# A change to a kernel

A Trainium2 kernel in raw Bass. Each change is traced through the code before it is run; then its result is given, and at the end why.

## The inputs

From the reference program:

~~~python
D_MODEL = 1024
BATCH = 1
SEQ = 1024
DEPTH = 2
N_META = 16
CHUNK = 64
NORM_EPS = 1e-6
GLA_HEADS = 4
GLA_DK = D_MODEL // (2 * GLA_HEADS)
GLA_DV = D_MODEL // GLA_HEADS
GLA_GATE_RANK = 16
GLA_GATE_NORMALIZER = 16.0
GLA_QK = GLA_HEADS * GLA_DK
GLA_V = GLA_HEADS * GLA_DV
GLA_IN = 2 * GLA_QK + 2 * GLA_V + GLA_GATE_RANK
GDN_HEADS = 8
GDN_DK = D_MODEL // GDN_HEADS
GDN_DV = 2 * GDN_DK
GDN_QK = GDN_HEADS * GDN_DK
GDN_V = GDN_HEADS * GDN_DV
GDN_IN = 2 * GDN_QK + 2 * GDN_V + 2 * GDN_HEADS
CONV_WIDTH = 4
N_GLA = (DEPTH + 1) // 2
N_GDN = DEPTH // 2
kernel_name = 'hybrid_gla_gdn_meta'
_drawn_inputs = setup_inputs
def setup_inputs(seed: int = 0) -> dict:
    key = jax.random.key(seed)
    ks = jax.random.split(key, 20)
    f32 = jnp.float32
    def nrm(k, shape, scale):
        return jax.random.normal(k, shape, f32) * scale
    x = nrm(ks[0], (BATCH, SEQ, D_MODEL), 1.0)
    meta_tokens = nrm(ks[1], (N_META, D_MODEL), 1.0)
    gla_norm = 1.0 + nrm(ks[2], (N_GLA, D_MODEL), 0.02)
    gla_w_in = nrm(ks[3], (N_GLA, D_MODEL, GLA_IN), D_MODEL ** -0.5)
    gla_w_gk = nrm(ks[4], (N_GLA, GLA_GATE_RANK, GLA_QK), GLA_GATE_RANK ** -0.5)
    gla_b_gk = nrm(ks[5], (N_GLA, GLA_QK), 0.02)
    gla_head_norm = 1.0 + nrm(ks[6], (N_GLA, GLA_DV), 0.02)
    gla_w_out = nrm(ks[7], (N_GLA, GLA_V, D_MODEL), GLA_V ** -0.5)
    gdn_norm = 1.0 + nrm(ks[8], (N_GDN, D_MODEL), 0.02)
    gdn_w_in = nrm(ks[9], (N_GDN, D_MODEL, GDN_IN), D_MODEL ** -0.5)
    gdn_conv_w = nrm(ks[10], (N_GDN, CONV_WIDTH, 2 * GDN_QK + GDN_V), CONV_WIDTH ** -0.5)
    a_init = jax.random.uniform(ks[11], (N_GDN, GDN_HEADS), f32, 1.0, 16.0)
    gdn_a_log = jnp.log(a_init)
    dt = jnp.exp(jax.random.uniform(ks[12], (N_GDN, GDN_HEADS), f32, math.log(1e-3), math.log(1e-1)))
    gdn_dt_bias = dt + jnp.log(-jnp.expm1(-dt))
    gdn_head_norm = 1.0 + nrm(ks[13], (N_GDN, GDN_DV), 0.02)
    gdn_w_out = nrm(ks[14], (N_GDN, GDN_V, D_MODEL), GDN_V ** -0.5)
    final_norm = 1.0 + nrm(ks[15], (D_MODEL,), 0.02)
    return {'x': x, 'meta_tokens': meta_tokens,
            'gla_norm': gla_norm, 'gla_w_in': gla_w_in, 'gla_w_gk': gla_w_gk, 'gla_b_gk': gla_b_gk,
            'gla_head_norm': gla_head_norm, 'gla_w_out': gla_w_out,
            'gdn_norm': gdn_norm, 'gdn_w_in': gdn_w_in, 'gdn_conv_w': gdn_conv_w, 'gdn_a_log': gdn_a_log,
            'gdn_dt_bias': gdn_dt_bias, 'gdn_head_norm': gdn_head_norm, 'gdn_w_out': gdn_w_out,
            'final_norm': final_norm}
def setup_inputs(seed=0):
    import zlib
    import numpy as np
    out = dict(_drawn_inputs(seed))
    spreads = {}
    factors = {'gla_b_gk': 8.0,
     'gla_head_norm': 4.598,
     'gdn_norm': 4.056,
     'gdn_head_norm': 5.749,
     'final_norm': 2.866}
    for name, (base, spread) in spreads.items():
        noise = np.random.default_rng([zlib.crc32(name.encode()), seed]).standard_normal(out[name].shape)
        drawn = base * np.exp(spread * noise) if base else spread * noise
        out[name] = jnp.asarray(drawn.astype(out[name].dtype))
    for name, factor in factors.items():
        out[name] = (out[name] * factor).astype(out[name].dtype)
    return out
~~~

## The kernel

This version passes the check below. Parts that the changes do not touch are left out, as marked.

~~~python
from contextlib import ExitStack
import math
import numpy as np
import concourse.bass as bass
from concourse import mybir
from concourse.alu_op_type import AluOpType as ALU
F32 = mybir.dt.float32
F32R = mybir.dt.float32r
I32 = mybir.dt.int32
ACT = mybir.ActivationFunctionType
AX = mybir.AxisListType
P = 128
D = 1024
KT = D // P
SEQ = 1024
# ... lines 16 to 18 left out
TP = P + SEQ
NT = TP // P
# ... lines 21 to 23 left out
GH, GDK, GDV = 4, 128, 256
GRANK = 16
GQK, GV = GH * GDK, GH * GDV
NH, NDK, NDV = 8, 128, 256
# ... lines 28 to 54 left out
def wait(eng, sem, value):
    if isinstance(value, int) and value <= 0:
        return
    eng.wait_ge(sem, value)
def waits_apart(eng, carrier, *waits):
    for s, v in waits:
        wait(eng, s, v)
# ... lines 62 to 66 left out
def store_tokens(sp, dst, tok, col, width, done):
    sp.dma_start(dst[PAD:P, ds(col, P)], tok[0:NMETA, 0, :]).then_inc(done, 16)
    sp.dma_start(dst[P:TP, ds(col, P)].rearrange("(t p) c -> p t c", p=P), tok[:, 1:NT, :]).then_inc(done, 16)
def gla_in(nc, S, T, x, meta, norm_w, w_in, w_gk, b_gk, head_norm):
# ... lines 71 to 78 left out
    with ExitStack() as ctx:
# ... lines 80 to 88 left out
        before, behind = (sb(n, [P, GH, NC2]) for n in ("fq", "fk"))
# ... lines 90 to 96 left out
        X = [Eb[:, :, :].rearrange("p h n -> p (h n)")[:, j * D:(j + 1) * D] for j in range(NX)]
# ... lines 98 to 109 left out
        bank = [ctx.enter_context(nc.psum_tensor(f"ai_p{b}", [P, ZW], F32)) for b in range(8)]
# ... lines 111 to 126 left out
        def lo_ready(eng, q):
            if q < KT and q % 2:
                wait(eng, S("ai_wlo_v"), q // 2 + 1)
            else:
                wait(eng, S("ai_wlo"), q // 2 + 1 if q < KT else q - KT // 2 + 1)
        def used(eng, q):
            if q % KT == KT - 1:
                eng.wait_ge(S("ai_mm"), (q // KT + 1) * NT)
            else:
                eng.wait_ge(S("ai_wused"), q // KT * (KT - 1) + q % KT + 1)
        @block.sync
        def _(sp):
# ... lines 139 to 184 left out
            def store_k(h):
                sp.wait_ge(S("ai_kfree"), 6 * h + 6)
                sp.dma_start(T.gla_qk[h, 1, :, PAD:TP], kT).then_inc(S("ai_k_out"), 16)
                sp.wait_ge(S("ai_kx"), h + 1)
                sp.dma_start(T.gla_kx[h, :, 1:, :], kx[:, :, :]).then_inc(S("ai_kx_out"), 16)
            def store_q(h):
                sp.wait_ge(S("ai_qfree"), 3 * h + 3)
                sp.dma_start(T.gla_qk[h, 0, :, PAD:TP], qT).then_inc(S("ai_q_out"), 16)
# ... lines 193 to 195 left out
                sp.dma_start(T.gla_qk[h, 2, :, PAD:TP], qB).then_inc(S("ai_qb_out"), 16)
# ... lines 197 to 243 left out
        def _(act):
# ... lines 245 to 255 left out
            def split(q):
# ... lines 257 to 259 left out
                act.activation(hi[:, q % NR, :], st[:, q % NST, :], ACT.Copy).then_inc(S("ai_whi"), 1)
            def split_tile(n):
# ... lines 262 to 266 left out
                act.activation(tile_of(hi, n % 4), st_tile(n), ACT.Copy).then_inc(S("ai_thi"), 1)
# ... lines 268 to 275 left out
            def gate_low():
                act.wait_ge(S("ai_low"), 1)
                for b, (s, m) in enumerate(SPANS):
                    act.activation(gl[:, s:s + m], bank[4 + b][32:32 + GRANK, 0:m], ACT.Copy).then_inc(S("ai_low1"), 1)
# ... lines 280 to 297 left out
            def first_chunks(h):
                act.wait_ge(S("ai_kfree"), 6 * h + 3)
                wait(act, S("ai_kx_out"), 16 * h)
                act.activation(kx[:, :, :], chunks(oT)[:, 0::2, :], ACT.Copy).then_inc(S("ai_kx"), 1)
# ... lines 302 to 322 left out
            act.activation(gw[:, :, 0:32], gst[:, :, 0:32], ACT.Copy).then_inc(S("ai_gwhi"), 1)
# ... lines 324 to 408 left out
        def _(dve):
# ... lines 410 to 415 left out
            def low(t):
# ... lines 417 to 431 left out
            def gate_abs(h):
# ... lines 433 to 442 left out
                dve.tensor_tensor(ax, ax, mn, ALU.subtract).then_inc(S("ai_abs"), 1)
            def gate_sums(h):
                ax, mn, bt = Eout[:, h, :], Enb[:, h, :], Eb[:, h, :]
                dve.wait_ge(S("ai_ln"), h + 1)
                dve.tensor_tensor(mn, mn, ax, ALU.subtract).then_inc(S("ai_log"), 1)
# ... lines 448 to 450 left out
                dve.tensor_tensor(ax[:, 0:NMETA], bc(bt[:, NMETA - 1:NMETA], [P, NMETA]), bt[:, 0:NMETA],
                                  ALU.subtract).then_inc(S("ai_left"), 1)
                real = chunks(bt)
                dve.tensor_tensor(chunks(ax), bc(real[:, :, C - 1:C], [P, SEQ // C, C]), real, ALU.subtract)\
# ... lines 455 to 468 left out
            def epi_k(h):
# ... lines 470 to 473 left out
                for dst, gate in ((oT, Eout), (kT, Enb)):
                    for b, (s, m) in enumerate(SPANS):
                        dve.tensor_tensor(dst[:, s:s + m], bank[b][:, 0:m], gate[:, h, s:s + m], ALU.mult)\
                           .then_inc(S("ai_kfree"), 1)
            def epi_q(h):
# ... lines 479 to 482 left out
                for b, (s, m) in enumerate(SPANS):
# ... lines 484 to 497 left out
            low(0)
            split_lo(1)
            low(1)
# ... lines 501 to 505 left out
            low(2)
            for t in range(3, NT):
                if t + 1 < NT:
                    scale(t + 1)
                low(t)
# ... lines 511 to 530 left out
        def _(pe):
# ... lines 532 to 546 left out
            def unit(g, u):
                free_banks(g, u)
                for kt in range(KT):
# ... lines 550 to 553 left out
                    for i, t in enumerate(UNITS[u]):
                        if g == 0 and kt == 0:
                            pe.wait_ge(S("ai_lo"), 2 * t + 2)
                        k = slice(t * P, (t + 1) * P)
                        for e, (h_, w_) in enumerate(((T.hn_hi, hi), (T.hn_hi, lo), (T.hn_lo, hi))):
# ... lines 559 to 565 left out
            def gate_low():
                pe.wait_ge(S("ai_gwlo"), 1)
                pe.wait_ge(S("ai_lo"), 2 * NT)
                for kt in range(KT):
                    for m_, w_, h_ in ((48, gw, T.hn_hi), (GRANK, gw, T.hn_lo)):
                        for b, (s, m) in enumerate(SPANS):
                            mm = pe.matmul(bank[4 + b][0:m_, 0:m], w_[:, kt, 0:m_], h_[:, kt, PAD + s:PAD + s + m],
                                           start=(kt == 0 and m_ == 48), stop=(kt == KT - 1 and m_ == GRANK), skip_group_check=True)
                mm.then_inc(S("ai_low"), 1)
            def logits(h):
# ... lines 576 to 579 left out
                for b, (s, m) in enumerate(SPANS):
# ... lines 581 to 597 left out
            def tile(n):
# ... lines 599 to 607 left out
                for kt in range(KT):
                    for e, (w_, h_) in enumerate(((w_hi, T.hn_hi), (w_hi, T.hn_lo), (w_lo, T.hn_hi))):
                        for b, (s, m) in enumerate(SPANS):
# ... lines 611 to 634 left out
                tile(n)
            tr_k(GH - 1, 2)
class Step:
    def __init__(self, t, j, n):
        self.t, self.j, self.n = t, j, n
    def back(self):
        return Step(self.t - 1, 1 - self.j, self.n if self.j else self.n - 1)
def over_steps(eng, body, tail, between=None):
    body(Step(0, 0, 0), False, False)
    body(Step(1, 1, 0), True, False)
    with eng.Fori(0, (NT - 3) // 2) as i:
        body(Step(i * 2 + 2, 0, i + 1), True, True)
        body(Step(i * 2 + 3, 1, i + 1), True, True)
    last = NT - 1
    if between:
        between()
    body(Step(last, 0, last // 2), True, True)
    tail(Step(last, 0, last // 2))
def split_w_out(nc, S, T, tag, w_out, whi, wlo, stage):
# ... lines 654 to 660 left out
    def hi(act, ks):
        for k in ks:
            act.wait_ge(S(f"{tag}_w_in{k % NS}"), 16 * (k // NS + 1))
            act.activation(whi[:, k, :], stage[k % NS], ACT.Copy).then_inc(S(f"{tag}_whi"), 1)
    def lo(pool, ks):
        for k in ks:
            pool.wait_ge(S(f"{tag}_w_in{k % NS}"), 16 * (k // NS + 1))
            pool.wait_ge(S(f"{tag}_whi"), k + 1)
            pool.tensor_tensor(wlo[:, k, :], stage[k % NS], whi[:, k, :].bitcast(F32), ALU.subtract)\
                .then_inc(S(f"{tag}_wlo"), 1)
    return load, hi, lo
def gla_scan(nc, S, T, A, H, bank, w_out, x, meta, next_norm):
    with ExitStack() as ctx:
        ctx.enter_context(nc.sbuf_tensor("as_all", [P, ARENA - A_DEC], F32))
        low, mid, high_ = A.row(A_DEC), A.row(LATE + KT * P), A.row(LATE + 7200)
        whi = low.take([P, KT, D], F32R)
        wlo = low.take([P, KT, D], F32R)
        qk = [low.take([P, GH, 3, P]), A.at(LATE + 5664, [P, GH, 3, P])]
        kx = [low.take([P, GH, C]), high_.take([P, GH, C])]
        ko = [low.take([P, GH, P]), A.at(LATE + 5152, [P, GH, P])]
        v = [low.take([P, GH, GDV]), A.at(LATE, [P, GH, GDV])]
        z = [low.take([P, GH, GDV]), A.at(LATE + 4128, [P, GH, GDV])]
        at = low.take([P, GH, P])
        sums = low.take([P, 2 * GH + 2])
        decs = low.take([P, GH, 1])
        assert low.end <= LATE
        hres = [mid.take([P, D]), mid.take([P, D])]
        St = mid.take([P, GH, GDV])
        assert mid.end <= LATE + 4128
# ... lines 690 to 694 left out
        assert high_.end <= ARENA
        ss, rs = sums[:, 0:GH], sums[:, GH:2 * GH]
        ss2, rs2 = sums[:, 2 * GH:2 * GH + 1], sums[:, 2 * GH + 1:2 * GH + 2]
        pO, pU = (bank[:, b:b + 2, :].rearrange("p a (h v) -> p (a h) v", v=GDV) for b in (0, 3))
        pA, pT = (bank[:, b, :].rearrange("p (h x) -> p h x", x=P) for b in (2, 5))
        pY = bank[:, 6:8, :]
        parts = [pT, pA]
        w_load, w_hi, w_lo = split_w_out(nc, S, T, "as", w_out, whi, wlo, [hn[:, :], hres[1][:, :], nw[:, :]])
        block = ctx.enter_context(nc.Block())
        NLOAD = 5
        W_FIRST, W_REST = range(3), range(3, KT)
        def is_last(s):
            return isinstance(s.t, int) and s.t == NT - 1
        @block.sync
        def _(sp):
            def load(s):
                t, j = s.t, s.j
                sem = S(f"as_in{j}")
                wait(sp, S("as_o"), t - 1)
# ... lines 714 to 718 left out
                sp.dma_start(ko[j][:, :, :].rearrange("p h d -> p (h d)"), T.gla_ko[ds(t * P, P), :]).then_inc(sem, 16)
                sp.dma_start(v[j][:, :, :].rearrange("p h d -> p (h d)"), T.gla_v[ds(t * P, P), :]).then_inc(sem, 16)
                sp.dma_start(z[j][:, :, :].rearrange("p h d -> p (h d)"), T.gla_z[ds(t * P, P), :]).then_inc(sem, 16)
            def load_residual(s):
                t, j = s.t, s.j
                sem = S(f"as_in_res{j}")
                if isinstance(t, int) and t == 0:
# ... lines 726 to 737 left out
            load(Step(0, 0, 0))
            w_load(sp, range(2 * len(W_FIRST)))
            load(Step(1, 1, 0))
            sp.wait_ge(S("as_hzero"), 1)
            load_residual(Step(0, 0, 0))
# ... lines 743 to 745 left out
            load_residual(Step(1, 1, 0))
            with sp.Fori(0, (NT - 3) // 2) as i:
                turn(Step(i * 2, 0, i), Step(i * 2 + 2, 0, i + 1))
                turn(Step(i * 2 + 1, 1, i), Step(i * 2 + 3, 1, i + 1))
            turn(Step(NT - 3, 0, (NT - 3) // 2), Step(NT - 1, 0, (NT - 1) // 2))
            sp.wait_ge(S("as_o"), NT - 1)
            sp.wait_ge(S("as_og"), GH * (NT - 1))
            H.load_weights(sp)
            store(Step(NT - 2, 1, (NT - 2) // 2))
            sp.wait_ge(S("as_y"), 2 * NT)
            H.load_small(sp)
            store(Step(NT - 1, 0, (NT - 1) // 2))
            sp.wait_ge(S("as_h1_out"), 16 * NT)
        @block.tensor
        def _(pe):
            pe.wait_ge(S("as_zero"), 1)
            def arrived(s):
                wait(pe, S(f"as_in{s.j}"), s.n * (16 * NLOAD) + 16 * NLOAD)
            def outer(s):
                wait(pe, S("as_su"), s.t * 4)
                for h in range(GH):
                    mm = pe.matmul(pU[:, h, :], ko[s.j][:, h, :], v[s.j][:, h, :], start=True, stop=True)
                mm.then_inc(S("as_u"), 1)
            def scores(s):
                q0, q1 = slice(0, C), slice(C, P)
                for h in range(GH):
                    for r in (q0, q1):
                        pe.matmul(pA[r, h, r], qk[s.j][:, h, 1, r], qk[s.j][:, h, 0, r], start=True, stop=True)
                for h in range(GH):
                    mm = pe.matmul(pA[q0, h, q1], kx[s.j][:, h, :], qk[s.j][:, h, 0, q1], start=True, stop=True)
                mm.then_inc(S("as_a"), 1)
            def transposes(src, name, s, before):
                for b in range(2):
                    wait(pe, *before(b))
                    for c in range(4):
                        kt = 4 * b + c
                        mm = pe.transpose(parts[b][:, c, :], src[:, kt * P:(kt + 1) * P], T.eye)
                    mm.then_inc(S(name), 1)
            def scan(s, has2):
                arrived(s)
                if not is_last(s):
                    outer(s)
                wait(pe, S("as_otlo"), s.t * 2)
                if isinstance(s.t, int) and s.t == 0:
                    pe.wait_ge(S("as_init"), 2)
                scores(s)
                wait(pe, S("as_og"), s.t * 4)
                wait(pe, S("as_su"), s.t * 4)
                for h in range(GH):
                    mm = pe.matmul(pO[:, h, :], qk[s.j][:, h, 2, :], St[:, h, :], start=(h % 2 == 0), stop=False,
                              skip_group_check=True)
                mm.then_inc(S("as_inter"), 1)
                wait(pe, S("as_at"), s.t + 1)
                for h in range(GH):
                    mm = pe.matmul(pO[:, h, :], at[:, h, :], v[s.j][:, h, :], start=False, stop=True,
                                   skip_group_check=True)
                mm.then_inc(S("as_o"), 1)
                if has2:
                    norm_out(s.back().back(), s)
            def norm_out(s2, s):
                wait(pe, S("as_hn"), s2.t + 1)
                ogs = hn[:, :]
                for b in range(2):
                    if b == 1 and s is not None:
                        wait(pe, S("as_at"), s.t + 1)
# ... lines 811 to 829 left out
            def outputs(s, has2):
# ... lines 831 to 833 left out
                for b in range(2):
                    if b == 1:
                        wait(pe, S("as_at"), s.t + 1)
# ... lines 837 to 858 left out
        def _(dve):
            dve.memset(at[:, :, :], 0.0).then_inc(S("as_init"), 1)
# ... lines 861 to 863 left out
            def update(s):
# ... lines 865 to 868 left out
                for h in range(GH):
                    dve.scalar_tensor_tensor(St[:, h, :], St[:, h, :], decs[:, h, 0:1],
                                             pU[:, h, :], ALU.mult, ALU.add).then_inc(S("as_su"), 1)
            def low(dst, hi, t, name, pre):
                for b in range(2):
                    wait(dve, S(f"as_{pre}hi"), t * 2 + b + 1)
                    dve.tensor_tensor(dst(b), parts[b][:, :, :], hi(b).bitcast(F32), ALU.subtract)\
                       .then_inc(S(f"as_{pre}lo"), 1)
            def norm_low(s):
                low(lambda b: T.hn_lo[:, 4 * b:4 * b + 4, ds(s.t * P, P)],
                    lambda b: T.hn_hi[:, 4 * b:4 * b + 4, ds(s.t * P, P)], s.t, "hn", "hn")
# ... lines 880 to 892 left out
            def body(s, has1, has2):
                if not is_last(s):
                    wait(dve, S("as_su"), s.t * 4)
                    dve.tensor_tensor(decs[:, :, :], T.dec[:, :, ds(s.t * 2, 1)], T.dec[:, :, ds(s.t * 2 + 1, 1)],
                                      ALU.mult).then_inc(S("as_dec"), 1)
                waits_apart(dve, T.dve_carrier,
                            (S("as_a"), s.t + 1),
                            (S("as_o"), s.t))
                dve.copy_predicated(at[:, :, :], bc(T.causal.bitcast(I32), [P, GH, P]), pA[:, :, :])\
                   .then_inc(S("as_at"), 1)
                if not is_last(s):
                    update(s)
                if has2:
                    norm_low(s.back().back())
                wait(dve, S("as_rs"), s.t + 1)
                wait(dve, S("as_in%d" % s.j), s.n * (16 * NLOAD) + 16 * NLOAD)
                wait(dve, S("as_oT"), s.t * 2)
                for h in range(GH):
                    dve.scalar_tensor_tensor(og[:, h, :], pO[:, h, :], rs[:, h:h + 1], z[s.j][:, h, :],
# ... lines 912 to 914 left out
                low(lambda b: oT_lo[:, 4 * b:4 * b + 4, :], lambda b: oT_hi[:, 4 * b:4 * b + 4, :], s.t, "ot", "ot")
# ... lines 916 to 918 left out
                norm_low(s.back())
                residual(s)
                normed(s)
                norm_low(s)
            over_steps(dve, body, tail)
        @block.scalar
        def _(act):
            w_hi(act, W_FIRST)
            def high(dst, s, name):
                for b in range(2):
                    wait(act, S(name), s.t * 2 + b + 1)
                    act.activation(dst(b), parts[b][:, :, :], ACT.Copy)\
                       .then_inc(S("as_othi" if name == "as_oT" else "as_hnhi"), 1)
            def norm_high(s):
                high(lambda b: T.hn_hi[:, 4 * b:4 * b + 4, ds(s.t * P, P)], s, "as_hnT")
            def squares2(s):
                wait(act, S("as_h1"), s.t * 2 + 2)
                wait(act, S("as_mean2"), s.t)
                wait(act, S("as_hnT"), s.t * 2)
                act.activation(hn[:, :], hres[s.j][:, :], ACT.Square, accum_out=ss2[:, :]).then_inc(S("as_ss2"), 1)
            def body(s, has1, has2):
                wait(act, S("as_o"), s.t + 1)
                wait(act, S("as_mean"), s.t)
                for h in range(GH):
                    wait(act, S("as_ss"), s.t * 4 + h)
                    act.activation(og[:, h, :], pO[:, h, :], ACT.Square, accum_out=ss[:, h:h + 1])\
                       .then_inc(S("as_ss"), 1)
                if has2:
                    norm_high(s.back().back())
                wait(act, S("as_y"), s.t * 2)
                high(lambda b: oT_hi[:, 4 * b:4 * b + 4, :], s, "as_oT")
                if has1:
                    squares2(s.back())
# ... lines 952 to 959 left out
        def _(pool):
# ... lines 961 to 969 left out
                pool.tensor_tensor(dst[:, :], dst[:, :], bc(T.minus_half[:, 0:1], list(dst.shape)), ALU.pow)\
                    .then_inc(S(out), 1)
            def rs_h1(s):
                rsqrt(rs2, ss2, D, s.t, (S("as_ss2"), s.t + 1), "as_mean2", "as_rs2", (S("as_hn"), s.t))
            def body(s, has1, has2):
                rsqrt(rs, ss, GDV, s.t, (S("as_ss"), s.t * 4 + 4), "as_mean", "as_rs", (S("as_og"), s.t * 4))
                if has1:
                    rs_h1(s.back())
                else:
                    w_lo(pool, W_REST)
            def tail(s):
                rs_h1(s)
            def between():
                pool.wait_ge(S("as_o"), NT - 1)
                H.zero(pool)
                H.low(pool)
# ... lines 986 to 1005 left out
def blocks(flat, stride, size, s):
    x = 2 * s * (stride + 1)
    v = flat[:, 0:size // (2 * s) * x].rearrange("p (m x) -> p m x", x=x)
    def at(first):
        return v[:, :, first:first + s * stride].rearrange("p m (a c) -> p m a c", c=stride)[:, :, :, 0:s]
    return at(0), at(s), at(s * stride + s), at(s * stride)
def invert(dve, sem, flat, stride, size, ct, tt, tmp):
    step = 0
    s = 2
    while 2 * s <= size:
        A, X, Cb, _ = blocks(flat, stride, size, s)
        pairs = size // (2 * s)
        np_ = flat.shape[0]
        if s <= 8:
# ... lines 1020 to 1034 left out
            for l in range(s):
                wait(dve, sem, step)
                dve.tensor_tensor(one if l else out, bc(A[:, :, :, l:l + 1], form), bc(acc[:, :, l:l + 1, :], form),
# ... lines 1038 to 1047 left out
        else:
# ... lines 1049 to 1070 left out
            for m in range(pairs):
                ttm = tt[:, m * s * s:(m + 1) * s * s].rearrange("p (o b a) -> p o b a", o=1, a=s)
                for r0 in range(0, s, g):
                    n = s - r0
                    prod = tmp[:, 0:g * s * n].rearrange("p (c b a) -> p c b a", b=s, a=n)
                    a_ = A[:, m, r0:r0 + g, r0:s].rearrange("p c (o a) -> p c o a", o=1)
                    wait(dve, sem, step)
                    dve.tensor_tensor(prod, bc(a_, [np_, g, s, n]), bc(ttm[:, :, :, r0:s], [np_, g, s, n]),
# ... lines 1079 to 1087 left out
class Arena:
    def __init__(self, nc, base):
        self.nc, self.base, self.made = nc, base, 0
    def at(self, offset, shape, dt=F32):
        self.made += 1
        return self.nc.alloc_sbuf_tensor_at(f"gdn{self.made}", shape, dt, offset=self.base + 4 * offset)
    def row(self, offset):
        def take(shape, dt=F32):
            at = row.end
            row.end = at + -(-math.prod(shape[1:]) // 8) * 8
            return self.at(at, shape, dt)
        row = Tensors()
        row.end, row.take = offset, take
        return row
FRONT, LATE, ARENA = 4192, 21360, 33976
AL_AT = FRONT + C * (2 * C + 1) + C * (C + 1) + 2 * 1024 + 128
A_DEC = GH * 2 * NT
A0 = 32
GW = A0 + NH
def gdn_ahead(E, A, w_in, a_log, dt_bias, conv_w):
# ... lines 1108 to 1111 left out
    st = A.at(LATE, [P, KT, P])
    hi = A.at(LATE + 4128, [P, KT, P], F32R)
    lo = A.at(LATE + 6176, [P, KT, P], F32R)
    g_hi = A.at(LATE + 5152, [P, KT, GW], F32R)
    g_st = A.at(LATE + 5152 + KT * GW, [P, KT, GW])
    g_lo = A.at(LATE + 5152 + 2 * KT * GW, [P, KT, GW], F32R)
    sc = A.at(FRONT, [P, 5 * L + CONV * P])
    H.al, H.dt = (A.at(AL_AT + 8 * n, [NH, 1]) for n in range(2))
# ... lines 1120 to 1131 left out
    def high(act):
        act.wait_ge(E("gd_w_in"), 16)
        act.activation(hi[:, :, :], st[:, :, :], ACT.Copy).then_inc(E("gd_hi"), 1)
        act.wait_ge(E("gd_gw_in"), 32)
        act.activation(g_hi[:, :, :], g_st[:, :, :], ACT.Copy).then_inc(E("gd_hi"), 1)
    def zero(pool):
        pool.memset(g_st[:, :, :], 0.0).then_inc(E("gd_zero"), 1)
    def low(pool):
        for n, (l_, s_, h_) in enumerate(((lo, st, hi), (g_lo, g_st, g_hi))):
            pool.wait_ge(E("gd_hi"), n + 1)
            pool.tensor_tensor(l_[:, :, :], s_[:, :, :], h_[:, :, :].bitcast(F32), ALU.subtract).then_inc(E("gd_lo"), 1)
    def product(pe, n, kt, e, b):
        w = ((hi, hi, lo), (g_hi, g_hi, g_lo))[n][e]
        x = (H.hn_hi, H.hn_lo, H.hn_hi)[e]
# ... lines 1146 to 1155 left out
    H.load_weights, H.load_small, H.high, H.zero, H.low = load_weights, load_small, high, zero, low
    H.product, H.products = product, products
    return H
def gdn_in(S, E, T, A, H, bank, w_in):
# ... lines 1160 to 1167 left out
    if True:
        early, late = A.row(FRONT), A.row(LATE)
# ... lines 1170 to 1175 left out
        x_at = late.end
# ... lines 1177 to 1222 left out
        def z_stored(eng, k):
            if k < G3 * TT:
                eng.wait_ge(S(f"ni_z_out{k % 4}"), 16 * (k // 4 + 1))
            else:
                eng.wait_ge(S(f"ni_zl_out{k % 2}"), 16 * ((k - G3 * TT) // 2 + 1))
# ... lines 1228 to 1557 left out
        def z_used(eng, p_):
            if p_ % KT == KT - 1:
                eng.wait_ge(S("ni_zdone"), (p_ // KT + 1) * TT)
            else:
                eng.wait_ge(S("ni_zmm"), p_ // KT * (KT - 1) + p_ % KT + 1)
        def scalar(act):
            def split_hi(n):
                act.wait_ge(S(f"ni_w_in{n % 2}"), 16 * (n // 2))
                wait(act, S("ni_mm"), n - 1)
                act.activation(hi[n % 2][:, :, :], st[n % 2][:, :, :], ACT.Copy).then_inc(S("ni_whi"), 1)
            def z_hi(p_):
# ... lines 1569 to 1576 left out
                act.activation(z_half(hi, p_), z_half(st, p_), ACT.Copy).then_inc(S("ni_zhi"), 1)
# ... lines 1578 to 1596 left out
            def scores_out(h, b):
                act.wait_ge(S("ni_sct"), 3 * h + b + 1)
                if b < 2:
                    wait(act, S(f"ni_sc_out{b}"), 32 * h)
                    act.activation(stg[b], (trA, trB)[b][:, :, :], ACT.Copy).then_inc(S("ni_sce"), 1)
                else:
                    act.activation(stgm[:, h, :], trA[0:NMETA, 0, 0:NMETA], ACT.Copy).then_inc(S("ni_sce"), 1)
# ... lines 1604 to 1639 left out
            def window(n):
# ... lines 1641 to 1660 left out
                if n == v_tile(0):
                    act.wait_ge(S("ni_sst"), 1)
                    act.activation(sst[:, :], trA[0:NH * TT, 0, :], ACT.Copy).then_inc(S("ni_sse"), 1)
# ... lines 1664 to 1694 left out
        def gpsimd(pool):
            def split_lo(n):
                pool.wait_ge(S("ni_whi"), n - 1)
                pool.tensor_tensor(lo[n % 2][:, :, :], st[n % 2][:, :, :], hi[n % 2][:, :, :].bitcast(F32),
                                   ALU.subtract).then_inc(S("ni_wlo"), 1)
            def z_lo(p_):
                pool.wait_ge(S("ni_zhi"), p_ + 1)
                pool.tensor_tensor(z_half(lo, p_), z_half(st, p_), z_half(hi, p_).bitcast(F32),
                                   ALU.subtract).then_inc(S("ni_zlo"), 1)
# ... lines 1704 to 1709 left out
        def vector(dve):
# ... lines 1711 to 1734 left out
            def gate_logs():
# ... lines 1736 to 1745 left out
                dve.tensor_tensor(ax, mx, ax, ALU.subtract).then_inc(S("ni_abs"), 1)
# ... lines 1747 to 1757 left out
            def distances():
# ... lines 1759 to 1769 left out
                dve.tensor_tensor(m_drows, bc(m_g[:, 0, :].rearrange("p (j o) -> p j o", o=1), form),
                                  bc(m_g[:, 0:1, :], form), ALU.subtract).then_inc(S("ni_dd"), 1)
# ... lines 1772 to 1780 left out
            def exponents():
# ... lines 1782 to 1789 left out
                for w, src in enumerate((0, 1, 0)):
                    dve.tensor_tensor(ex[:, w, :], gs[:, 0, :], ln[:, src, :], ALU.subtract).then_inc(S("ni_expo"), 1)
                dve.wait_ge(S("ni_last"), 2)
                dve.tensor_tensor(kd[:, 1, :], kd[:, 0, :], ln[:, 0, :], ALU.subtract).then_inc(S("ni_expo"), 1)
                dve.tensor_tensor(kd[:, 0, :], kd[:, 0, :], ln[:, 0, :], ALU.subtract).then_inc(S("ni_expo"), 1)
                dve.tensor_tensor(m_kd[:, :], m_kd[:, :], m_ln[:, :], ALU.subtract).then_inc(S("ni_expo"), 1)
# ... lines 1796 to 1810 left out
            def systems():
                dve.wait_ge(S("ni_exps"), 9)
                for n, s in enumerate((1, 2, 4, 8, 16)):
                    low = blocks(dm, C, C, s)[3]
                    dve.memset(low, 0.0).then_inc(S("ni_dlow"), 1)
# ... lines 1816 to 1917 left out
def gdn_scan(S, T, A, bank, F, w_out, head_norm, out_norm, out):
# ... lines 1919 to 1923 left out
    if True:
# ... lines 1925 to 1933 left out
        behind.end = ahead.end
# ... lines 1935 to 1966 left out
        def lo_made(eng, kk):
            if on_pool(kk):
                eng.wait_ge(S("ns_wlo_p"), kk // 2)
            else:
                eng.wait_ge(S("ns_wlo"), 1 if kk == 0 else (kk + 1) // 2 + 1)
        pK, pQ = (bank[:, 2 * p:2 * p + 2, :].rearrange("p a (b v) -> p (a b) v", v=NDV) for p in range(2))
# ... lines 1973 to 1976 left out
        def tokens(eng, dst, src, row, n, rows, sem):
            for p in range(2):
                eng.dma_start(dst[rows[p], :, :].rearrange("t h d -> t (h d)"),
# ... lines 1980 to 2087 left out
        def tensor(pe):
            def pairs():
                for hp in range(HP):
                    for p in range(2):
                        yield hp, p, value_half(hp, p)
            def quarters():
                for hp in (0, 2, 1, 3):
                    for p in range(2):
                        yield hp, p, value_half(hp, p)
            def out_project(t):
# ... lines 2098 to 2102 left out
                for kk in range(KO):
# ... lines 2104 to 2107 left out
                    for e, (o, w_) in enumerate(((oT_hi, whi), (oT_hi, wlo), (oT_lo, whi))):
# ... lines 2109 to 2124 left out
            def meta(fill):
                pe.wait_ge(S("ni_zev"), F.tiles + 2)
                pe.wait_ge(S("ns_in_m"), 96)
                for hp, p, q in pairs():
                    mm = pe.matmul(pK[RM[q], hp, :], um[RM[p], hp, :], vm[RM[p], hp, :], start=(hp % 2 == 0),
                                   stop=True, skip_group_check=True)
# ... lines 2131 to 2134 left out
                for rnd in range(2):
                    for a in range(2):
                        for p in range(2):
                            hp = 2 * rnd + a
                            mm = pe.matmul(pS[rnd][p][:, a, :], ktm[RM[p], hp, :], vn[RM[p], hp, :], start=True, stop=True)
# ... lines 2140 to 2145 left out
            def chunk(m, fill):
# ... lines 2147 to 2151 left out
                for hp, p, q in pairs():
                    hd = 2 * hp + p
                    pe.matmul(pK[R[p], hp, :], kq[m % 2][:, hd, p, :], St[:, hd, :], start=(hp % 2 == 0), stop=True,
                              skip_group_check=True)
                    mm = pe.matmul(pQ[R[1 - p], hp, :], kq[m % 2][:, hd, 1 - p, :], St[:, hd, :], start=(hp % 2 == 0),
                                   stop=False, skip_group_check=True)
                mm.then_inc(S("ns_x"), 1)
                if j == 0 and m >= 2:
                    outputs(m - 1)
                fill(after_x)
                pe.wait_ge(S(f"ns_in_ua{m % 2}"), 96 * (m // 2 + 1))
                pe.wait_ge(S("ns_r"), m + 1)
                for hp, p, q in quarters():
                    mm = pe.matmul(pK[R[q], hp, :], ua[m % 2][R[p], hp, 0, :], v[R[p], hp, :],
                                   start=(hp % 2 == 0), stop=True, skip_group_check=True)
                mm.then_inc(S("ns_v"), 1)
                fill(after_v)
                pe.wait_ge(S("ns_vn0"), m + 1)
                pe.wait_ge(S("ns_vn1"), m + 1)
                for hp, p, q in quarters():
                    mm = pe.matmul(pQ[R[1 - p], hp, :], ua[m % 2][R[q], hp, 1, :], vn[R[q], hp, :], start=False,
                                   stop=True, skip_group_check=True)
# ... lines 2174 to 2181 left out
                for rnd in range(2):
                    for a in range(2):
                        for p in range(2):
                            hp = 2 * rnd + a
                            mm = pe.matmul(pS[rnd][p][:, a, :], kt[m % 2][R[p], hp, :], vn[R[p], hp, :], start=True, stop=True)
# ... lines 2187 to 2192 left out
            def fill(k):
                for _ in range(k):
                    next(stream, None)
# ... lines 2196 to 2205 left out
        def scalar(act):
# ... lines 2207 to 2211 left out
            def high(m):
                half = m % 2
                for b in range(2):
                    act.wait_ge(S("ns_oT"), 2 * m + b + 1)
                    act.activation(oT_hi[:, 8 * b:8 * b + 8, half * C:half * C + C], pT[b], ACT.Copy)\
# ... lines 2217 to 2225 left out
            def split(kk):
# ... lines 2227 to 2229 left out
                act.activation(w_row(kk)[0], raw, ACT.Copy, scale=hnw[:, k:k + 1]).then_inc(S("ns_whi"), 1)
                if on_pool(kk):
                    act.wait_ge(S("ns_whi"), kk + 1)
                    act.activation(raw, raw, ACT.Copy, scale=hnw[:, k:k + 1]).then_inc(S("ns_wsc"), 1)
# ... lines 2234 to 2242 left out
            def chunk(m):
# ... lines 2244 to 2252 left out
                act.activation(vn[:, 0:2, :], pK[:, 0:2, :], ACT.Copy).then_inc(S("ns_vn0"), 1)
# ... lines 2254 to 2261 left out
                for hp in range(HP):
                    act.activation(scrap[:, 2 * hp:2 * hp + 2, :], pQ[:, hp, :].rearrange("p (a b) -> p a b", b=P),
                                   ACT.Square, accum_out=ss[:, hp:hp + 1]).then_inc(S("ns_ss"), 1)
# ... lines 2265 to 2269 left out
            act.activation(vn[RM[0], :, :], pK[RM[0], :, :], ACT.Copy).then_inc(S("ns_mvn"), 1)
# ... lines 2271 to 2276 left out
        def vector(dve):
            def lo(m):
                half = m % 2
                for b in range(2):
                    dve.wait_ge(S("ns_othi"), 2 * m + b + 1)
                    dve.tensor_tensor(oT_lo[:, 8 * b:8 * b + 8, half * C:half * C + C], pT[b],
                                      oT_hi[:, 8 * b:8 * b + 8, half * C:half * C + C].bitcast(F32), ALU.subtract)\
                       .then_inc(S("ns_otlo"), 1)
            def residual(t, half):
                dve.wait_ge(S("ns_y"), 2 * t + half + 1)
                dve.wait_ge(S(f"ns_in_h{t % 2}"), 16 * (t // 2 + 1))
                c = slice(half * 512, half * 512 + 512)
# ... lines 2289 to 2294 left out
            def split_low(kk):
# ... lines 2296 to 2298 left out
                dve.scalar_tensor_tensor(w_lo, w_raw(kk), hnw[:, k:k + 1], w_hi.bitcast(F32),
                                         ALU.mult, ALU.subtract).then_inc(S("ns_wlo"), 1)
            SPLITS = {(0, 1): (0,), (1, 1): (1,), (2, 1): (3, 5), (3, 0): (7,), (3, 1): (9, 11, 13, 15)}
            def others(m, place):
                for kk in SPLITS.get((m, place), ()):
                    split_low(kk)
            def chunk(m):
                t, j = m // 2, m % 2
                dve.wait_ge(S("ns_in_v"), 32 * m + 32)
                dve.wait_ge(S("ns_x"), m + 1)
                dve.tensor_tensor(v[:, :, :], v[:, :, :], pK[:, :, :], ALU.subtract).then_inc(S("ns_r"), 1)
                if j == 0 and m >= 2:
                    lo(m - 1)
                if j and m >= 5:
                    final((m - 5) // 2)
                dve.wait_ge(S("ns_v"), m + 1)
                if m:
                    dve.wait_ge(S("ns_ds"), 2 * m)
                else:
                    dve.wait_ge(S("ns_mds"), 2)
                dve.tensor_copy(vn[:, 2:4, :], pK[:, 2:4, :]).then_inc(S("ns_vn1"), 1)
# ... lines 2320 to 2330 left out
                for hp in range(HP):
                    dve.scalar_tensor_tensor(og_[:, hp, :], pQ[:, hp, :], ss[:, hp:hp + 1], og_[:, hp, :],
# ... lines 2333 to 2341 left out
            dve.tensor_copy(vn[RM[1], :, :], pK[RM[1], :, :]).then_inc(S("ns_mvn"), 1)
# ... lines 2343 to 2356 left out
        def gpsimd(pool):
# ... lines 2358 to 2387 left out
            def split_low(kk):
                pool.wait_ge(S("ns_wsc"), kk // 2)
                w_hi, w_lo = w_row(kk)
                pool.tensor_tensor(w_lo, w_raw(kk), w_hi.bitcast(F32), ALU.subtract).then_inc(S("ns_wlo_p"), 1)
# ... lines 2392 to 2408 left out
def gdn(nc, S, E, T, A, H, bank, w_in, w_out, head_norm, out_norm, out):
    with nc.sbuf_tensor("gdn", [P, ARENA + 8], F32), nc.Block() as block:
        F = gdn_in(S, E, T, A, H, bank, w_in)
        B = gdn_scan(S, T, A, bank, F, w_out, head_norm, out_norm, out)
# ... lines 2413 to 2432 left out
def build(nc, a, out):
    T = Tensors()
    with ExitStack() as ctx:
        S = Sems(nc)
# ... lines 2437 to 2440 left out
        T.k_dram, T.starts_dram = a["k"], a["starts"]
        T.gla_qk = dram("gla_qk", [GH, 3, P, TP])
        T.gla_kx = dram("gla_kx", [GH, P, NT, C])
        T.gla_ko = dram("gla_ko", [TP, GQK])
        T.gla_v = dram("gla_v", [TP, GV])
        T.gla_z = dram("gla_z", [TP, GV])
        T.h1 = dram("h1", [TP, D])
        T.gdn_kq = dram("gdn_kq", [NCH, P, NH, 2, C])
        T.gdn_k = dram("gdn_k", [L, NQK])
        T.gdn_v = dram("gdn_v", [L, NV])
        T.gdn_z = dram("gdn_z", [SEQ, NV])
        T.gdn_gb = dram("gdn_gb", [2, NH * NCH, C])
        T.gdn_gbm = dram("gdn_gbm", [NH, 2, NMETA])
        T.gdn_sc = dram("gdn_sc", [P, C, 2 * C])
        T.gdn_scm = dram("gdn_scm", [NH, NMETA, NMETA])
        T.gdn_qss = dram("gdn_qss", [NH * SEQ // C, C])
        T.gdn_ua = dram("gdn_ua", [P, C, 2 * C])
        T.gdn_uam = dram("gdn_uam", [NH, NMETA, NMETA])
        T.gdn_ek = dram("gdn_ek", [NCH, NH, 2 * C])
        T.gdn_dec = dram("gdn_dec", [P])
        T.gdn_kdm = dram("gdn_kdm", [NH, NMETA])
        T.k = sb("consts", [P, K_END])
        T.eye = T.k[:, K_EYE:K_EYE + P]
        T.causal = T.k[:, K_CAUSAL:K_CAUSAL + P].rearrange("p (o c) -> p o c", o=1)
        T.minus_half = sb("minus_half", [P, 1])
# ... lines 2466 to 2473 left out
        T.pe_carrier = lambda: nc.tensor.ldweights(zero_w[:, :], tile_position=(0, 0))
        T.dve_carrier = lambda: nc.vector.tensor_copy(spare[0][:, 0:1], spare[0][:, 1:2])
        T.pool_carrier = lambda: nc.gpsimd.tensor_tensor(spare[1][:, 0:1], spare[1][:, 1:2], spare[1][:, 1:2], ALU.add)
        T.cw = sb("conv_taps", [P, CONV, (2 * NQK + NV) // P])
        T.kd2 = sb("gdn_kd2", [P, HP, NCH])
        T.kd2m = sb("gdn_kd2m", [P, HP])
        T.decb = sb("gdn_decb", [P, NH, NCH])
        with ExitStack() as hctx:
            base = -(-nc.sbuf_base // 32) * 32
            sb("hn", [P, 2 * KT * TP + 8], F32, hctx)
            T.hn_hi, T.hn_hi_f32, T.hn_lo, T.hn_lo_f32 = (
                nc.alloc_sbuf_tensor_at(name, [P, KT, TP], dt, offset=base + at)
                for name, dt, at in (("hn_hi", F32R, 0), ("hn_hi_f32", F32, 0),
                                     ("hn_lo", F32R, 4 * KT * TP), ("hn_lo_f32", F32, 4 * KT * TP)))
            A, E = Arena(nc, -(-nc.sbuf_base // 32) * 32), Sems(nc)
            H = gdn_ahead(E, A, a["gdn_w_in"], a["gdn_a_log"], a["gdn_dt_bias"], a["gdn_conv_w"])
            H.hn_hi, H.hn_lo, H.starts_dram = T.hn_hi, T.hn_lo, T.starts_dram
            with ExitStack() as gctx:
# ... lines 2492 to 2494 left out
                bank = hctx.enter_context(nc.psum_tensor("banks", [P, 8, 512], F32))
                H.bank = bank
                gla_scan(nc, S, T, A, H, bank, a["gla_w_out"], a["x"], a["meta"], a["gdn_norm"])
                S.give_back()
            gdn(nc, S, E, T, A, H, bank, a["gdn_w_in"], a["gdn_w_out"], a["gdn_head_norm"], a["final_norm"], out)
# ... lines 2500 to 2520 left out
~~~

## The check

Each version is built for the chip and then run in the instruction-level simulator with its race detector on. The run must end, and the outputs must be finite and agree with the reference within bounds. A version can fail by a data race, a semaphore race, a deadlock, NaN or inf, wrong values, a read of memory that it has not written, or a refusal by the build. The simulator fills memory that was never written with NaN and refuses most reads of bytes that still belong to an earlier tile. The race detector takes semaphore waits and drains, with what follows from them, as order. Queue order serves between TensorE's matmuls and transposes, except in the row-tile case below; on another engine it does not order a compute instruction's write after an earlier compute instruction's read, whatever the distance. It also counts as data races, when nothing orders them, two engines on one PSUM bank and 32-partition quadrant, reads included; two matmuls from different row tiles of one tiling mode into one bank and quadrant; and two Pool instructions in which different Q7 cores both read or both write the same 16 partitions, the cores being counted from each operand's start partition. A wait on an engine's compute instruction covers its earlier compute instructions. Most reads of SBUF or PSUM bytes last written under another tensor's name are refused, padding included.

## Change 1, to the kernel above

~~~diff
--- before.py
+++ after.py
@@ -2160,8 +2160,9 @@
                     outputs(m - 1)
                 fill(after_x)
                 pe.wait_ge(S(f"ns_in_ua{m % 2}"), 96 * (m // 2 + 1))
-                pe.wait_ge(S("ns_r"), m + 1)
                 for hp, p, q in quarters():
+                    if p == 0 and hp < 2:
+                        pe.wait_ge(S("ns_r"), 2 * m + hp + 1)
                     mm = pe.matmul(pK[R[q], hp, :], ua[m % 2][R[p], hp, 0, :], v[R[p], hp, :],
                                    start=(hp % 2 == 0), stop=True, skip_group_check=True)
                 mm.then_inc(S("ns_v"), 1)
@@ -2306,7 +2307,8 @@
                 t, j = m // 2, m % 2
                 dve.wait_ge(S("ns_in_v"), 32 * m + 32)
                 dve.wait_ge(S("ns_x"), m + 1)
-                dve.tensor_tensor(v[:, :, :], v[:, :, :], pK[:, :, :], ALU.subtract).then_inc(S("ns_r"), 1)
+                for a in range(2):
+                    dve.tensor_tensor(v[:, a::2, :], v[:, a::2, :], pK[:, a::2, :], ALU.subtract).then_inc(S("ns_r"), 1)
                 if j == 0 and m >= 2:
                     lo(m - 1)
                 if j and m >= 5:
~~~

### Trace

1. The hunks.
 - Hunk 1, `chunk` in `tensor`: `pe.wait_ge(S("ns_r"), m + 1)` before the `ns_v` group goes. Inside the loop over `quarters()`, a wait on `2 * m + hp + 1` comes before the matmul when `p == 0 and hp < 2`. It touches `pK`, `ua`, `v` and semaphore `ns_r`.
 - Hunk 2, `chunk` in `vector`: the single subtract of `pK` from `v` becomes two over `a::2`, each adding 1 to `ns_r`. It touches `v`, `pK` and `ns_r`.

2. Counts on `ns_r`. Each chunk now adds 2. Chunk m=0 gives 1 after a=0 and 2 after a=1; chunk m=1 gives 3 and 4; chunk m=5 gives 11 and 12. `quarters()` yields hp in the order 0, 2, 1, 3, with p = 0 then 1. The new wait therefore fires at (0, p0) for `2m + 1` and at (1, p0) for `2m + 2`. For m=0 these are 1 and 2; for m=5 they are 11 and 12; for the last chunk `2m + 2` equals the total added. The counts can be reached, and there is one incrementing engine in the printed lines. Any other waiter on `ns_r` would be in the lines left out; the printed ones show none. No deadlock arises here.

3. Operands of the split subtract. `v[:, a::2, :]` and `pK[:, a::2, :]` name pairs hp = a and a+2, with 256 elements each. `pK` is the only PSUM input, `v` is in SBUF, and the output is in SBUF, so the instruction is legal for VectorE. The heads of `pK` step by 256 fp32, so a step of two heads is 512 fp32, which is one bank. Partitions stay in dim 0. The two instructions have disjoint bytes in `v`, and each output is its own input, so no order between the two is needed.

4. Does each matmul have its `v` operand? Group (0, p) and (2, p) read `v[R[p], 0 or 2, :]`, which a=0 wrote; the wait for `2m + 1` covers that. Groups hp 1 and 3 come after the wait for `2m + 2`, which covers a=1. The data dependency through `v` is ordered.

5. Is `pK` ordered between the matmuls and the subtract? `pK` comes from `bank[:, 2 * p:2 * p + 2, :].rearrange("p a (b v) -> p (a b) v", v=NDV)` with p=0. A bank is 512 fp32 and `NDV` is 256, so hp 0 and 1 are in bank 0, and hp 2 and 3 are in bank 1. The split by `a::2` therefore does not divide by bank: a=0 reads half of bank 0 and half of bank 1, and a=1 reads the other half of each.

6. Chunk m=0 by hand. `ns_x` reaches 1; the vector queue runs a=0, and `ns_r` becomes 1. The tensor queue passes `ns_r >= 1` and, with `ua` in place, issues hp 0 into `pK[R[q], 0, :]`, in bank 0. Meanwhile a=1 reads `pK[:, 1::2, :]`, which is hp 1 in bank 0 and hp 3 in bank 1, on all 128 partitions. The matmul on hp 0 writes bank 0, and the two on hp 2 write bank 1. Whatever `value_half` returns, `R[q]` lies inside the partitions that the subtract reads, so bank and quadrant are shared.

7. Is there another wait that orders these? `ns_in_ua` concerns a load, and `ns_x` is added by the tensor engine itself. `fill(after_x)` precedes the wait for `2m + 1`; its contents are partly left out, but the output projections it feeds have no printed reason to wait for a=1 of this chunk. The next wait that covers a=1 is the one for `2m + 2`, which stands after the four matmuls on hp 0 and 2. So these four are unordered with a=1. The former single wait covered the whole read.

8. Are the bytes also hurt? The columns of hp 0 and hp 1 differ, so the value itself is not overwritten. The matmul with `start=(hp % 2 == 0)` clears bits but not data, as the Trainium skill's PSUM page says, so the unread half of the bank keeps its data. The harm is the collision: the same page says that a TensorE write and a VectorE read in one bank and quadrant at once raise an error even at disjoint columns. The check counts this as a data race.

9. Remaining place: `start` for hp 1 and 3 is false, and the order 0, 2, 1, 3 still puts the clearing matmul of each bank first. `vn` copies wait on `ns_v`, added after all eight matmuls, so nothing downstream changes.

10. Weighing. The counts, the operands and the flow through `v` close. The one fault is in steps 5 to 7: matmuls on hp 0 and 2 in banks 0 and 1 against the a=1 subtract reading those banks, from the first chunk. It does not depend on the values, and a race detector that follows semaphore order meets it in chunk 0. The forecast is a data race on a PSUM bank.

Verdict before the run: it fails with a data race (chance of passing: 4 in 100).

### Result

The version failed with a data race.

~~~text
PsumBankConflict: PSUM bank conflict (core 0): PE WRITE(banks) and the earlier DVE READ(banks) both use PSUM bank 0, partitions 0-31, and nothing orders them: the earlier instruction is DVE instruction #733 and engine PE is only synchronized with DVE instructions through #732.
Prior Instruction I-13310 : DVE TensorTensor out=[dt.float32@gdn80_4487_set+256:[[1024, 128], [512, 2], [1, 256]]] in=[dt.float32@gdn80_4487_set+256:[[1024, 128], [512, 2], [1, 256]], dt.float32@banks_set+256:[[4096, 128], [512, 2], [1, 256]]] op=AluOpType.subtract  update:S[ns_r]++1
Current Instruction I-9097 :  PE Matmult wait:S[ns_r]>=1 out=[dt.float32@banks_set:[[4096, 64], [1, 256]]] in=[dt.float32@gdn80_4487_set:[[1024, 64], [1, 256]], dt.float32@gdn93_4500_set:[[512, 64], [1, 64]]] start_tensor_calc=True stop_tensor_calc=True tile_size=(64, 64) tile_position=(0, 0) 
~~~

## Trying a fix

Steps 5 to 7 found it: PE's write of `banks` waits for `ns_r` >= 1, while DVE #733, the a=1 subtract, reads bank 0 at offset 256. The halves must follow banks, heads 0-1 and 2-3, with a wait before each bank's first matmul.

~~~diff
--- before.py
+++ after.py
@@ -2162,6 +2162,6 @@
                 pe.wait_ge(S(f"ns_in_ua{m % 2}"), 96 * (m // 2 + 1))
                 for hp, p, q in quarters():
-                    if p == 0 and hp < 2:
-                        pe.wait_ge(S("ns_r"), 2 * m + hp + 1)
+                    if p == 0 and hp % 2 == 0:
+                        pe.wait_ge(S("ns_r"), 2 * m + hp // 2 + 1)
                     mm = pe.matmul(pK[R[q], hp, :], ua[m % 2][R[p], hp, 0, :], v[R[p], hp, :],
                                    start=(hp % 2 == 0), stop=True, skip_group_check=True)
@@ -2309,5 +2309,6 @@
                 dve.wait_ge(S("ns_x"), m + 1)
                 for a in range(2):
-                    dve.tensor_tensor(v[:, a::2, :], v[:, a::2, :], pK[:, a::2, :], ALU.subtract).then_inc(S("ns_r"), 1)
+                    c = slice(2 * a, 2 * a + 2)
+                    dve.tensor_tensor(v[:, c, :], v[:, c, :], pK[:, c, :], ALU.subtract).then_inc(S("ns_r"), 1)
                 if j == 0 and m >= 2:
                     lo(m - 1)
~~~

The matmuls on hp 0 write bank 0 after its only subtract, while the second subtract reads bank 1. Those on hp 2 wait for `2 * m + 2`, and hp 1 and 3 follow in the queue. Each `v` pair is ready, and two increments per chunk meet both counts. The remaining risk is a left-out wait on `ns_r` that still counts one per chunk; the printed code shows none, so a pass is likely. Chance of passing: 90 in 100.

The patched version passed the check.

The run confirms that the patched version's counts are met and that the pair is no longer reported as a conflict; it was not run on a chip. The patch cures the fault: each piece reads one bank, which its wait covers. It gives up part of the change's overlap, since only the two matmuls on hp 0 may start before the second subtract ends, where the change allowed four. Both hunks were tested together only.

## Why change 1 failed

The deciding rule is the one on the PSUM page of the Trainium skill: guard by bank and quadrant, not by address. Before the change, the wait for `m + 1` covered one subtract that read all of `pK`, so every matmul of the group followed the whole read. A chip can be harmed where the two overlap in time: the page measures `PSUM_COLLISION` for a TensorE write against a VectorE read at disjoint columns, mostly with wrong data for the reader.

The trace in hindsight. The forecast was right, and by the real cause. Step 5 decided it, by finding that "The split by `a::2` therefore does not divide by bank"; steps 6 and 7 reached the reported pair in chunk 0, and they hold.

Step 7 rested partly on the left-out contents of `fill`; the message settles that they supplied no order. Step 9 rested on left-out lines for the ScalarE copy's wait on `ns_v`, which the failing run did not test; the patched version passed with those lines unchanged. Step 8 left out that a colliding reader mostly gets wrong data.

To carry over. When one PSUM read is split so that TensorE may start earlier, work out which bank each piece reads: a strided split can leave every bank half unread, and the released matmul must not write a bank and quadrant that a later piece still reads.
